# A change to a kernel

A Trainium2 kernel in raw Bass. Each change is traced through the code before it is run; then its result is given, and at the end why.

## The inputs

From the reference program:

~~~python
D_MODEL = 1024
BATCH = 1
SEQ = 512
DEPTH = 1
DEC_BATCH = 8
DEC_SEQ = 4
PAST_LEN = 1024
PAGE_SIZE = 128
D_CONV = D_MODEL // 2
CONV_GROUPS = 8
CONV_W = 3
N_HEADS = 4
HEAD_DK = 64
HEAD_DV = 2 * HEAD_DK
D_ATTN = N_HEADS * HEAD_DV
D_MIX = D_CONV + D_ATTN
D_IN = 3 * D_CONV + 3 * D_ATTN
N_MEM = 256
MEM_HEADS = 4
MEM_DH = D_MODEL // MEM_HEADS
D_FF = 2816
FFN_W = 3
REL_BUCKETS = 32
REL_MAX_EXACT = 16
REL_MAX_DIST = 128
Q_BLOCK = 128
EPS = 1e-6
NEG = -1e30
kernel_name = "hymba_conv_diffattn_decoder_step"
~~~

The reference program's inputs, by name, type and shape:

~~~text
x_prompt: float32 [1, 512, 1024]
x_sample: float32 [8, 4, 1024]
mem_prompt: float32 [1, 256, 1024]
cache_k: float32 [1, 80, 128, 4, 128]
cache_v: float32 [1, 80, 128, 4, 128]
page_table: int32 [8, 8]
state_conv_mix: float32 [1, 8, 2, 512]
state_conv_ffn: float32 [1, 8, 2, 5632]
cache_mem_k: float32 [1, 8, 256, 4, 256]
cache_mem_v: float32 [1, 8, 256, 4, 256]
rel_bias: float32 [32, 4]
norm_mix_w: float32 [1, 1024]
w_in: float32 [1, 1024, 3072]
conv_mix_w: float32 [1, 3, 512]
conv_mix_b: float32 [1, 512]
lambda_q1: float32 [1, 64]
lambda_k1: float32 [1, 64]
lambda_q2: float32 [1, 64]
lambda_k2: float32 [1, 64]
subln_w: float32 [1, 128]
w_out: float32 [1, 1024, 1024]
norm_cross_w: float32 [1, 1024]
norm_mem_w: float32 [1, 1024]
w_cq: float32 [1, 1024, 1024]
w_ckv: float32 [1, 1024, 2048]
w_co: float32 [1, 1024, 1024]
norm_ffn_w: float32 [1, 1024]
w_up: float32 [1, 1024, 5632]
conv_ffn_w: float32 [1, 3, 5632]
conv_ffn_b: float32 [1, 5632]
w_down: float32 [1, 2816, 1024]
norm_final_w: float32 [1024]
~~~

## The kernel

This version passes the check below. Parts that the changes do not touch are left out, as marked.

~~~python
from contextlib import ExitStack
import numpy as np
import concourse.bass as bass
from concourse import mybir
F32 = mybir.dt.float32
F32R = mybir.dt.float32r
I32 = mybir.dt.int32
ALU = mybir.AluOpType
ACT = mybir.ActivationFunctionType
AX = mybir.AxisListType
P = 128
D_MODEL, SEQ, DEC_BATCH, DEC_SEQ, PAST, PAGE = 1024, 512, 8, 4, 1024, 128
D_CONV, HEADS, DK, DV, N_MEM, D_FF, BUCKETS = 512, 4, 64, 128, 256, 2816, 32
# ... lines 14 to 16 left out
KT = D_MODEL // P
CT = D_CONV // P
FT = D_FF // P
HALF_P, HALF_S = SEQ // 2, DEC_BATCH * DEC_SEQ // 2
HALF = HALF_P + HALF_S
TOK = 2 * HALF
BLOCK = [0, P, HALF + HALF_S, HALF + HALF_S + P]
NPAGES = PAST // PAGE
GROUPS, GB = 2, 4
# ... lines 26 to 28 left out
PAGE_RING, C_PAGE_RING = 16, 8
# ... lines 30 to 67 left out
        tiles.append(dict(phase=phase, kind=kind, i=i, weight=weight, row0=row0, kt=rows // P,
                          col=col, first=all(w["phase"] != phase for w in tiles), n=len(tiles)))
# ... lines 70 to 76 left out
        for j, kind in enumerate(("gb", "gc", "u")):
# ... lines 78 to 86 left out
    for phase, kind, i in FFN_ORDER:
# ... lines 88 to 93 left out
TILES = make_tiles()
TILE = {(t["phase"], t["kind"], t["i"]): t["n"] for t in TILES}
def make_schedule():
# ... lines 97 to 108 left out
    tile("in", "q", 3)
    s += [("near",), ("q_blocks",)]
    fill = [("in", "k", h) for h in range(HEADS)] + [("in", "v", h) for h in range(HEADS)]
# ... lines 112 to 137 stand in the diff
    for u in range(len(units) + 4):
        tick = []
        if 0 <= u - 1 < len(units):
# ... lines 141 to 159 left out
    late = []
    for part in plan:
        f = fill.pop(0)
        tile(*f)
        if f[1] == "u":
            part = part + [("conv", f[2]), ("mix", f[2])]
# ... lines 166 to 173 stand in the diff
    for n, step in enumerate(ticks):
        if n == 3:
            s.append(("s_out", 1))
# ... lines 177 to 192 left out
        if step[0] == "p_score":
            s.extend(late[:1])
            late = late[1:]
# ... lines 196 to 198 left out
        tile(phase, "add" if phase == "out" else "mem", n)
# ... lines 200 to 216 left out
        if n == 0:
            s.append(("mem_out", KT - 1))
    s.append(("cq_blocks",))
# ... lines 220 to 228 stand in the diff
        if 1 <= j < 9:
            s.append(("c_mix", *units[j - 1]))
        if j < 8:
            s.append(("c_score", *units[j]))
        if 1 <= j < 9:
# ... lines 234 to 247 stand in the diff
            s += [("apply", "up", n - 1), ("squares", n - 1, "x")]
        if n in (4, 6):
            s.append(("state_in", (n - 4) // 2))
    s += [("apply", "up", KT - 1), ("squares", KT - 1, "x")]
    for phase, kind, n in FFN_ORDER:
# ... lines 253 to 273 left out
            break
    return s
SCHEDULE = make_schedule()
# ... lines 277 to 287 stand in the diff
           (0, 1): "F2", (1, 1): "F3", (2, 1): "T0", (3, 1): "T1", (4, 1): "S1"}
Y_ENGINE = {(i, j): "act" if (i + j) % 2 == 0 else "dve" for i in range(5) for j in range(2)}
def number_fills():
    count = dict(S0=0, S1=0, T0=0, T1=0, F0=0, F1=0, F2=0, F3=0)
    out, held = [], {}
    def use(slot):
        count[slot] += 1
        return slot, count[slot] - 1
    for step in SCHEDULE:
        kind = step[0]
        uses = [use(slot) for slot in FILLS.get(kind, [])]
# ... lines 299 to 308 stand in the diff
            uses = uses[:1]
        if kind == "s_pv":
            if step[2] == 0:
                held["s", step[1]] = use("S1")
            uses = [held["s", step[1]]]
        if kind in ("s_new", "s_norm"):
# ... lines 315 to 319 left out
        if kind in ("p_norm", "p_scale"):
# ... lines 321 to 338 left out
        if kind == "state_out":
            uses = [use("T0" if step[1] % 2 == 0 else "T1")]
        latest = {slot: n - 1 for slot, n in count.items()}
# ... lines 342 to 349 stand in the diff
def cross_page(g, cache, kt, b):
    return ((g * 2 + (cache == "v")) * 2 + kt) * GB + b
def build(nc, t):
    ctx = ExitStack()
    with ctx:
        sems = {}
        def sem(name):
            if name not in sems:
                sems[name] = ctx.enter_context(nc.semaphore(name))
            return sems[name]
        def sb(name, shape, dtype=F32, stack=ctx, side=None):
            return stack.enter_context(nc.sbuf_tensor(name, shape, dtype, side=side))
# ... lines 362 to 378 left out
        norm_area = sb("norm_area", [P, 7 * TOK])
        def lend(area, start, shape):
            n = int(np.prod(shape))
            v = area[:, start:start + n]
            if len(shape) == 1:
                return v
            names = " ".join(f"d{i}" for i in range(len(shape)))
            return v.rearrange(f"p ({names}) -> p {names}", **{f"d{i}": m for i, m in enumerate(shape)})
# ... lines 387 to 389 left out
        right = ExitStack()
        early_pages = [sb(f"early_pages{i}", [P, KT, TOK], F32, right, "right") for i in range(2)]
        right.close()
        right = ExitStack()
        b_hi = sb("b_hi", [P, KT, TOK], F32R, right, "right")
        b_lo = sb("b_lo", [P, KT, TOK], F32R, right, "right")
        right.close()
        right = ExitStack()
        c_hi = sb("c_hi", [P, KT, TOK], F32R, right, "right")
        c_lo = sb("c_lo", [P, KT, TOK], F32R, right, "right")
# ... lines 400 to 406 stand in the diff
        one = ExitStack()
        q_t = sb("q_t", [P, HEADS, TOK], F32, one)
        k_t = sb("k_t", [P, HEADS, TOK], F32, one)
        v_tok = sb("v_tok", [P, 5, HEADS * DV], F32, one)
# ... lines 411 to 418 left out
        turned = sb("turned", [P, 2 * GB * 4 * P], F32, one)
# ... lines 420 to 423 left out
        page_ids = sb("page_ids", [1, DEC_BATCH * NPAGES], I32, one)
        one.close()
        x_tok = lend(pages, 0, (4, D_MODEL))
        p_exp = lend(pages, 0, (2, 2, SEQ))
# ... lines 428 to 434 stand in the diff
        rel = turned[:, 1536 + DIST:1536 + DIST + HEADS]
        mem_tok = lend(turned, 0, (2, D_MODEL))
        mem_t = lend(turned, 2 * D_MODEL, (KT, N_MEM))
        mix_in = v_tok[:, 0, :]
        lams = lend(v_tok[:, 1, :], 0, (4, DK))
        gates = lend(norm_area, 0, (2, TOK))
# ... lines 441 to 446 left out
        k_out = o_sb
# ... lines 448 to 454 left out
        qc_rows = sb("qc_rows", [P, KT, DEC_BATCH, 32], F32, two)
        c_pages = sb("c_pages", [P, C_PAGE_RING, D_MODEL], F32, two)
# ... lines 457 to 474 left out
        proj = [ctx.enter_context(nc.psum_tensor(f"proj{i}", [P, 2, 512], F32)) for i in range(2)]
        score = ctx.enter_context(nc.psum_tensor("score", [P, 2, 512], F32))
        bank = {"S0": score[:, 0, :], "S1": score[:, 1, :]}
        for name in ("T0", "T1"):
            bank[name] = ctx.enter_context(nc.psum_tensor(name, [P, 512], F32))[:, :]
# ... lines 480 to 486 left out
        full = {s: sem(f"full_{s}") for s in ("S0", "S1", "T0", "T1", "F0", "F1", "F2", "F3")}
        free = {s: sem(f"free_{s}") for s in ("S0", "S1", "T0", "T1", "F0", "F1", "F2", "F3")}
        ready = {ph: sem(f"ready_{ph}") for ph in ("in", "mem", "cq", "up", "final")}
        def page(n):
            slot = n % PAGE_RING
            if slot >= 2 * GB:
                return pages[:, (slot - 2 * GB) * HEADS * DV:(slot - 2 * GB + 1) * HEADS * DV]
            area = early_pages[slot // GB][:, CT:KT, :].rearrange("p a b -> p (a b)")
            return area[:, slot % GB * HEADS * DV:(slot % GB + 1) * HEADS * DV]
        def wait_full(eng, use):
            eng.wait_ge(full[use[0]], use[1] + 1)
# ... lines 498 to 500 left out
        def wait_taken(eng, slot, n):
            eng.wait_ge(free[slot], n + 1)
        def wait_tile_out(eng, n):
            eng.wait_ge(tile_out[n % 2], n // 2 + 1)
        def free_dims(ap, start, dims):
            return bass.AP(ap.tensor, ap.offset + start, [list(ap.ap[0])] + [list(d) for d in dims])
# ... lines 507 to 539 left out
        use_of = {step: uses for step, uses, _ in NUMBERED}
        latest_at = {step: latest for step, _, latest in NUMBERED}
        attn_parts = {s: n for n, s in enumerate(s for s in SCHEDULE if s[0] in ("s_out", "p_out"))}
        LAST = len(TILES) - 1
        block = ctx.enter_context(nc.Block())
        @block.sync
        def _(sp):
            def load_weights(n):
# ... lines 548 to 550 left out
                if n >= W_RING:
                    sp.wait_ge(tile_done, n - W_RING + 1)
                src = t[w["weight"]][0, w["row0"]:w["row0"] + w["kt"] * P, w["col"]:w["col"] + P]
                sp.dma_start(w_raw[:, n % W_RING, 0:w["kt"], :],
                             src.rearrange("(k p) n -> p k n", p=P)).then_inc(w_loaded[n % W_RING], 16)
            def load_self(g, cache, kq):
                src = t["cache_k" if cache == "k" else "cache_v"]
                order = [(b, pg) for b in range(GB) for pg in range(2)]
                if cache == "v":
                    order = [(b, pg) for pg in range(2) for b in range(GB)]
                physical = []
# ... lines 562 to 568 stand in the diff
                    if before < 0:
                        if n == 2 * GB:
                            sp.wait_ge(free["T1"], use_of["x_in", 4][1][1] + 1)
                            sp.wait_ge(free["T0"], use_of["x_in", 4][0][1] + 1)
                    else:
# ... lines 574 to 585 stand in the diff
                for b in range(GB):
                    n = cross_page(g, cache, kt, b)
                    before = n - C_PAGE_RING
# ... lines 589 to 603 stand in the diff
                sp.dma_start(x_tok[:, i, :], xp[:, i, :]).then_inc(sem(f"x_loaded{i}"), 16)
            load_weights(0)
            sp.dma_start(x_tok_s[0:32, :], t["x_sample"].rearrange("b q c -> (b q) c")).then_inc(sem("x_loaded4"), 16)
            sp.dma_start(page_ids[:, :], t["page_table"].rearrange("(o b) n -> o (b n)", o=1)).then_inc(sem("ids_loaded"), 16)
            for n in range(1, 4):
                load_weights(n)
            sp.wait_ge(sem("ids_loaded"), 16)
# ... lines 611 to 614 left out
            for step, uses, latest in NUMBERED:
                kind, arg = step[0], step[1] if len(step) > 1 else None
                if kind == "tile":
                    load_weights(step[1] + 4)
                    if step[1] == TILE["cq", "cq", 0]:
                        sp.wait_ge(tile_done, MEM_FIRST + 1)
                        sp.wait_ge(sem("k_saved"), 128)
                        sp.wait_ge(sem("v_saved"), 32)
                        sp.wait_ge(sem("mix_saved"), 32)
                        load_cross(*cross_loads.pop(0))
                    if step[1] == TILE["cq", "cq", 3]:
                        load_cross(*cross_loads.pop(0))
                    if step[1] == CO_FIRST + 1:
                        sp.wait_ge(tile_done, CO_FIRST + 1)
                        sp.wait_ge(sem("mv_saved"), 16)
                        sp.wait_ge(sem("mk_saved0"), 16 * 4)
# ... lines 631 to 645 stand in the diff
                    for half in range(2):
                        wait_taken(sp, *use_of["y_out", arg, half][0])
                    if arg < 4:
                        sp.dma_start(t["out_y_prompt"][0, arg * P:(arg + 1) * P, :], y_out[arg]
# ... lines 650 to 789 left out
        def _(pe):
            def tile(n, latest, first_half):
# ... lines 792 to 799 left out
                for k in range(middle) if first_half else range(middle, w["kt"]):
# ... lines 801 to 815 left out
                    for a, (wt, act) in enumerate(((w_h, hi), (w_h, lo), (w_l, hi))):
                        for half in range(halves):
                            mm = pe.matmul(proj[n % 2][:, half, 0:width], wt,
# ... lines 819 to 822 left out
            def last_half(half):
# ... lines 824 to 827 left out
                for k in range(TILES[LAST]["kt"]):
# ... lines 829 to 833 left out
                    mm = pe.matmul(out, w_l, hi[:, k, cols], start=False, stop=(k == TILES[LAST]["kt"] - 1))
                mm.then_inc(tile_done if half else sem("last_half_done"), 1)
            def turn(use, parts):
                wait_empty(pe, use)
                for src, col in parts:
                    rows = src.shape[0]
                    width = int(np.prod(src.shape[1:]))
                    mm = pe.transpose(bank[use[0]][0:width, col:col + rows], src, ident[0:rows, 0:rows])
                mm.then_inc(full[use[0]], 1)
            for step, uses, latest in NUMBERED:
# ... lines 844 to 851 left out
                elif kind == "x_in":
                    pe.wait_ge(sem("ident_loaded"), 16)
                    pe.wait_ge(sem(f"x_loaded{arg}"), 16)
                    src = x_tok[:, arg, :] if arg < 4 else x_tok_s[0:32, :]
                    for j in range(2):
                        turn(uses[j], [(src[:, (4 * j + d) * P:(4 * j + d + 1) * P], d * P) for d in range(4)])
                elif kind == "norm":
                    m = norms.index(arg)
                    pe.wait_ge(sem("ones_set"), 1)
                    if arg == "final":
                        wait_empty(pe, uses[0])
                        pe.wait_ge(sem("sums_added"), KT * m + KT - 1)
                        for i in range(5):
                            first = BLOCK[i] if i < 4 else HALF_P
                            pe.wait_ge(sem("last_squared"), 1 if i < 2 else 2)
                            pe.matmul(bank["S0"][:, i:i + 1], sums[:, first:first + P], ones[:, 0:1], start=True, stop=False)
                            mm = pe.matmul(bank["S0"][:, i:i + 1], square[:, 1, first:first + P], ones[:, 0:1],
                                           start=False, stop=True)
                        mm.then_inc(full["S0"], 1)
# ... lines 871 to 877 left out
                elif kind == "bias":
# ... lines 879 to 881 left out
                    pe.matmul(bank["S0"][0:HEADS, 0:DIST], rel[0:BUCKETS + 1, :], onehot[0:BUCKETS + 1, :],
                              start=True, stop=True).then_inc(full["S0"], 1)
                elif kind in ("tile", "half_tile"):
                    tile(arg, latest, kind == "half_tile")
                elif kind in ("k_out", "v_out"):
                    wait_tile_out(pe, TILE["in", kind[0], arg])
                    if kind == "k_out":
                        turn(uses[0], [(block_cols(k_t, arg, i), i * P) for i in range(4)])
                        turn(uses[1], [(block_cols(k_t, arg, 4), 0)])
# ... lines 891 to 929 stand in the diff
                                           k_t[:, h, HALF_P:HALF + HALF_S], start=(h == 0), stop=(h == HEADS - 1))
                        mm.then_inc(full["S1"], 1)
                elif kind == "s_turn":
                    pe.wait_ge(sem("s_prob"), arg + 1)
                    turn(uses[0], [(s_sb[:, j * P:(j + 1) * P], j * P) for j in range(4)])
                    turn(uses[1], [(s_sb[:, (4 + j) * P:(5 + j) * P], j * P) for j in range(4)])
                    turn(uses[2], [(s_sb[:, PAST:PAST + 32], 0)])
                elif kind == "s_pv":
                    g, kq = step[1:]
                    if kq == 0:
                        wait_empty(pe, uses[0])
                        wait_taken(pe, *use_of["s_turn", g][1])
                        wait_taken(pe, *use_of["s_turn", g][2])
                        pe.wait_ge(sem("s_keys_zero"), 1)
                    for pg in range(2):
                        for b in range(GB):
                            n = self_page(g, "v", kq, b, pg)
                            pe.wait_ge(sem(f"page_loaded{n % PAGE_RING}"), 16 * (n // PAGE_RING + 1))
                            mm = pe.matmul(bank["S1"][32 * b:32 * b + 32, :], s_keys[:, (2 * kq + pg) * GB + b, :],
                                           page(n), start=(kq == 0 and pg == 0), stop=False,
                                           tile_position=(0, 32 * b))
                        mm.then_inc(sem("v_pages_read"), 1)
                elif kind == "s_new":
                    use = use_of["v_out", HEADS - 1][1]
                    wait_taken(pe, *use)
                    for b in range(GB):
                        mm = pe.matmul(bank["S1"][32 * b:32 * b + 32, :], s_keys[0:32, 8 * GB + b, :],
# ... lines 957 to 961 left out
                elif kind == "p_score":
# ... lines 963 to 966 left out
                    for half in range(i // 2 + 1):
                        first = half * HALF_P
                        width = min((i + 1) * P - first, HALF_P)
                        for c in range(2):
# ... lines 971 to 973 left out
                            mm = pe.matmul(bank[uses[c][0]][:, first:first + width], block_cols(q_t[rows, :, :], h, i),
# ... lines 975 to 983 left out
                elif kind == "p_pv":
# ... lines 985 to 991 left out
                    for j in range(i + 1):
                        mm = pe.matmul(bank["T1"][:, h * P:(h + 1) * P], p_keys[:, u % 2, j, :],
# ... lines 994 to 1008 left out
                elif kind == "mem_out":
                    wait_tile_out(pe, TILE["mem", "mem", arg])
                    src = mk_t[:, arg, :] if arg < KT else mv_t[:, arg % 2, :]
                    turn(uses[0], [(src[:, i * P:(i + 1) * P], i * P) for i in range(2)])
                elif kind == "c_score":
                    hp, i = step[1:]
                    if hp == 0 and i == 0:
                        for d in (KT - 2, KT - 1):
                            wait_tile_out(pe, TILE["cq", "cq", d])
                    wait_empty(pe, uses[0])
                    for h2 in range(2):
                        for d in range(2):
                            mm = pe.matmul(bank["S1"][:, h2 * N_MEM:(h2 + 1) * N_MEM],
                                           block_cols(qc_t, 2 * (2 * hp + h2) + d, i),
                                           mk_t[:, 2 * (2 * hp + h2) + d, :], start=(d == 0), stop=(d == 1))
                    mm.then_inc(full["S1"], 1)
                elif kind == "c_turn":
                    hp, i = step[1:]
                    v = 4 * hp + i
                    pe.wait_ge(sem("c_prob"), v + 1)
                    turn(uses[0], [(c_exp[:, v % 2, h2, kt * P:(kt + 1) * P], (2 * h2 + kt) * P)
                                   for h2 in range(2) for kt in range(2)])
                elif kind == "c_pv":
                    wait_taken(pe, *use_of["mem_out", 2 * KT - 1][0])
                    wait_taken(pe, *use_of["c_turn", 1, 3][0])
                    wait_empty(pe, uses[0])
                    for kt in range(2):
# ... lines 1036 to 1059 stand in the diff
                    pe.wait_ge(sem("cs_prob"), arg + 1)
                    turn(uses[0], [(c_s[:, kt * P:(kt + 1) * P], kt * P) for kt in range(2)])
                elif kind == "cs_pv":
                    g, kt = step[1:]
                    if kt == 0:
                        wait_empty(pe, uses[0])
                        wait_empty(pe, uses[1])
                        wait_taken(pe, *use_of["cs_turn", g][0])
                    for half in range(2):
                        for b in range(GB):
                            n = cross_page(g, "v", kt, b)
                            if half == 0:
                                pe.wait_ge(sem(f"c_page_loaded{n % C_PAGE_RING}"), 16 * (n // C_PAGE_RING + 1))
                            mm = pe.matmul(bank[uses[half][0]][32 * b:32 * b + 32, :], cs_keys[:, kt, 32 * b:32 * b + 32],
                                           c_pages[:, n % C_PAGE_RING, half * 512:(half + 1) * 512], start=(kt == 0), stop=(kt == 1),
                                           tile_position=(0, 32 * b))
                        if kt == 1:
                            mm.then_inc(full[uses[half][0]], 1)
                    if kt == 0:
                        mm.then_inc(sem("cv_pages_read"), 1)
# ... lines 1080 to 1101 left out
        def _(act):
# ... lines 1103 to 1133 left out
            for step, uses, latest in NUMBERED:
# ... lines 1135 to 1147 left out
                elif kind == "x_in":
                    wait_full(act, uses[0])
                    src = quads[uses[0][0]]
# ... lines 1151 to 1171 left out
                        wait_tile_out(act, TILE[phase, "add", step[1]])
# ... lines 1173 to 1223 left out
                elif kind == "bias":
                    wait_full(act, uses[0])
                    act.activation(dist_vec[0:HEADS, :], bank["S0"][0:HEADS, 0:DIST], ACT.Copy).then_inc(free["S0"], 1)
                elif kind == "tile":
# ... lines 1228 to 1233 left out
                    if w["kind"] == "mem":
# ... lines 1235 to 1239 left out
                        act.activation(dst, out[:, 0, 0:N_MEM], ACT.Copy).then_inc(tile_out[arg % 2], 1)
                elif kind == "k_out":
                    wait_full(act, uses[1])
                    if arg:
                        act.wait_ge(sem("k_saved"), 32 * arg)
                    act.activation(k_out_s, bank["T1"][0:32, 0:P], ACT.Copy).then_inc(free["T1"], 1)
                elif kind == "v_out":
# ... lines 1247 to 1256 stand in the diff
                                   ).then_inc(sem("s_exp"), 1)
                elif kind == "s_norm":
                    wait_full(act, uses[0])
# ... lines 1260 to 1266 left out
                    rstd_of(small[:, 9:10], small[:, 8:9], 1.0 / DV).then_inc(sem("s_rstd"), 1)
                    act.wait_ge(sem("s_row_scale"), arg + 1)
                    for h in range(HEADS):
                        cols = slice(h * P, (h + 1) * P)
                        ins = act.activation(o_sb[:, cols], bank["S1"][:, cols], ACT.Copy, scale=small[:, 10 + h:11 + h])
                        ins.then_inc(sem("act_side") if h < HEADS - 1 else free["S1"], 1)
# ... lines 1273 to 1312 left out
                elif kind == "mix_out":
                    wait_full(act, uses[0])
                    act.activation(mix_out[0:18, :], bank["S0"][0:18, :], ACT.Copy).then_inc(free["S0"], 1)
                elif kind == "mem_out":
                    wait_full(act, uses[0])
                    src = bank["T0"][:, 0:N_MEM].rearrange("p (i c) -> p i c", c=P)
                    if arg < KT:
                        if arg >= 2:
                            act.wait_ge(sem(f"mk_saved{arg % 2}"), 16 * (arg // 2))
                        act.activation(m_stage[:, arg % 2, :, :], src, ACT.Copy).then_inc(free["T0"], 1)
# ... lines 1323 to 1325 left out
                elif kind == "c_score":
                    v = 4 * step[1] + step[2]
                    act.wait_ge(sem("c_max"), v + 1)
                    for h2 in range(2):
                        col = 2 * (v % 2) + h2
                        act.activation(c_exp[:, v % 2, h2, :], bank["S1"][:, h2 * N_MEM:(h2 + 1) * N_MEM], ACT.Exp,
                                       bias=c_small[:, col:col + 1], accum_out=c_small[:, 4 + col:5 + col]
                                       ).then_inc(sem("act_side") if h2 == 0 else free["S1"], 1)
# ... lines 1334 to 1343 stand in the diff
                                   ).then_inc(sem("cs_exp"), 1)
                elif kind == "cs_turn":
                    wait_full(act, uses[0])
                    act.activation(cs_keys, bank["T0"][:, 0:N_MEM].rearrange("p (i c) -> p i c", c=P), ACT.Copy
                                   ).then_inc(free["T0"], 1)
                elif kind == "cs_out":
                    wait_full(act, uses[0])
                    ins = act.activation(o_cross[:, 0:512], bank["S0"], ACT.Copy)
                    ins.then_inc(free["S0"], 1)
# ... lines 1353 to 1359 left out
                elif step == ("state_in", 0):
                    wait_full(act, uses[0])
                    act.activation(f_prefix[:, 0:FT, :], bank["T0"][:, 0:FT * 16].rearrange("p (i c) -> p i c", c=16),
                                   ACT.Copy).then_inc(free["T0"], 1)
# ... lines 1364 to 1401 left out
        def _(dve):
# ... lines 1403 to 1406 left out
                ins.then_inc(sem("dve_step"), 1)
                dve.wait_ge(sem("dve_step"), chain[0])
            def side(ins):
                chain[0] += 1
                ins.then_inc(sem("dve_step"), 1)
            def settle():
                dve.wait_ge(sem("dve_step"), chain[0])
# ... lines 1414 to 1434 left out
            for step, uses, latest in NUMBERED:
# ... lines 1436 to 1450 left out
                elif kind == "x_in":
                    wait_full(dve, uses[1])
                    src = quads[uses[1][0]]
# ... lines 1454 to 1563 left out
                elif kind == "conv":
# ... lines 1565 to 1570 left out
                    wait_taken(dve, *use_of["setup_2",][1])
# ... lines 1572 to 1584 left out
                elif kind == "k_out":
                    wait_full(dve, uses[0])
                    if arg:
                        dve.wait_ge(sem("k_saved"), 32 * arg)
                    dve.tensor_copy(k_out, bank["T0"]).then_inc(free["T0"], 1)
# ... lines 1590 to 1602 stand in the diff
                        dve.wait_ge(sem("near_ready"), 2)
                    far = near_s[:, 0:1]
                    if kq < 3:
                        dve.tensor_scalar(s_sb[:, kq * 256:kq * 256 + 256], bank["S0"][:, 0:256], far, None, ALU.add
                                          ).then_inc(free["S0"], 1)
                    else:
                        side(dve.tensor_scalar(s_sb[:, 768:896], bank["S0"][:, 0:P], far, None, ALU.add))
                        dve.tensor_tensor(s_sb[:, 896:1024], bank["S0"][:, P:2 * P], near_s[:, 0:P], ALU.add
                                          ).then_inc(free["S0"], 1)
                        wait_full(dve, uses[1])
                        dve.wait_ge(sem("new_bias_ready"), 8)
                        dve.tensor_tensor(s_sb[:, PAST:PAST + 32], bank["S1"][:, 0:32], new_bias[:, g, :], ALU.add
# ... lines 1615 to 1622 stand in the diff
                    done(dve.tensor_tensor(small[:, 3:4], small[:, 2:3], lam_row[:, :], ALU.mult))
                    dve.tensor_scalar(s_sb, s_sb, small[:, 3:4], None, ALU.mult).then_inc(sem("s_prob"), 1)
                elif kind == "s_turn":
                    for j, use in enumerate(uses[:2]):
                        wait_full(dve, use)
                        src = bank[use[0]].rearrange("p (a r) -> p a r", r=32)
# ... lines 1629 to 1633 left out
                    src = bank["T0"][0:32, 0:P].rearrange("p (a r) -> p a r", r=32)
# ... lines 1635 to 1657 left out
                    dve.scalar_tensor_tensor(out=b_lo[:, CT:KT, cols], in0=quads["T0"], scalar=sub_w[:, 0:1],
                                             in1=b_hi[:, CT:KT, cols].bitcast(F32), op0=ALU.mult,
                                             op1=ALU.subtract).then_inc(free["T0"], 1)
# ... lines 1661 to 1683 left out
                    dve.tensor_tensor(o_blk.rearrange("p (h d) -> p h d", h=HEADS), quads["T1"],
                                      free_dims(small[:, 32:36], 0, [(1, HEADS), (0, DV)]), ALU.mult
                                      ).then_inc(free["T1"], 1)
# ... lines 1687 to 1710 left out
                elif kind == "c_mix":
                    v = 4 * step[1] + step[2]
                    wait_taken(dve, *use_of["c_score", step[1], step[2]][0])
                    r = c_small[:, 8 + 2 * (v % 2):10 + 2 * (v % 2)]
                    done(dve.reciprocal(r, c_small[:, 4 + 2 * (v % 2):6 + 2 * (v % 2)]))
                    for h2 in range(2):
                        e = c_exp[:, v % 2, h2, :]
                        ins = dve.tensor_scalar(e, e, r[:, h2:h2 + 1], None, ALU.mult)
                        side(ins) if h2 == 0 else ins.then_inc(sem("c_prob"), 1)
                elif kind == "c_turn":
                    wait_full(dve, uses[0])
                    hp, i = step[1:]
                    dve.tensor_copy(c_keys[:, 4 * hp:4 * hp + 4, i * P:(i + 1) * P], quads["T0"]).then_inc(free["T0"], 1)
                elif kind == "c_pv":
# ... lines 1725 to 1734 stand in the diff
                        wait_full(dve, uses[0])
                        dve.tensor_copy(c_s[:, kt * P:(kt + 1) * P], bank["S0"][:, 0:P]).then_inc(free["S0"], 1)
                elif kind == "cs_soft":
                    wait_taken(dve, *use_of["ck_score", arg, 1, 1][0])
# ... lines 1739 to 1742 left out
                elif kind == "cs_out":
                    wait_full(dve, uses[1])
                    dve.tensor_copy(o_cross[:, 512:1024], bank["T1"]).then_inc(free["T1"], 1)
# ... lines 1746 to 1758 left out
                    dve.tensor_copy(f_prefix[:, FT:2 * FT, :], bank["T1"][:, 0:FT * 16].rearrange("p (i c) -> p i c", c=16)
                                    ).then_inc(free["T1"], 1)
# ... lines 1761 to 1783 left out
                elif kind == "state_out":
                    if arg % 2:
                        wait_full(dve, uses[0])
                        dve.tensor_copy(f_rows[0:18, arg * 512:(arg + 1) * 512], bank["T1"][0:18, :]).then_inc(free["T1"], 1)
                elif kind == "last_half":
                    half, out = arg, proj[LAST % 2][:, arg, 0:HALF]
                    dve.wait_ge(tile_done if half else sem("last_half_done"), LAST + 1 if half else 1)
# ... lines 1791 to 1799 left out
_OUTS = [("y_prompt", (1, SEQ, D_MODEL)), ("y_sample", (DEC_BATCH, DEC_SEQ, D_MODEL)),
         ("k_prompt", (1, 1, SEQ, HEADS, 2 * DK)), ("v_prompt", (1, 1, SEQ, HEADS, DV)),
         ("k_sample", (1, DEC_BATCH, DEC_SEQ, HEADS, 2 * DK)), ("v_sample", (1, DEC_BATCH, DEC_SEQ, HEADS, DV)),
# ... lines 1803 to 1814 stand in the diff
    for name, a in given.items():
        arrays[f"in_{name}"] = a
        t[name] = nc.dram_tensor(f"in_{name}", a.shape, mybir.dt.from_np(a.dtype), kind="ExternalInput").ap()
    for name, shape in _OUTS:
        t[f"out_{name}"] = nc.dram_tensor(f"out_{name}", shape, F32, kind="ExternalOutput").ap()
# ... lines 1820 to 1823 left out
~~~

## The check

Each version is built for the chip and then run in the instruction-level simulator with its race detector on. The run must end, and the outputs must be finite and agree with the reference within bounds. A version can fail by a data race, a semaphore race, a deadlock, NaN or inf, wrong values, a read of memory that it has not written, or a refusal by the build. The simulator fills memory that was never written with NaN and refuses most reads of bytes that still belong to an earlier tile.

## Change 1, to the kernel above

~~~diff
--- before.py
+++ after.py
@@ -112,26 +112,18 @@
     fill += [("in", kind, c) for c in range(CT) for kind in ("gb", "gc", "u")]
     after = {("in", "k", h): [("k_out", h)] for h in range(HEADS)}
     after |= {("in", "v", h): [("v_out", h)] for h in range(HEADS)}
-    def turns(g, kq, hp, behind=None):
-        steps = []
-        for j in range(2):
-            steps.append(("k_turn", g, kq, hp, j))
-            if behind:
-                steps.append(("k_score", g, *behind, j))
-        return steps
     def keys(g, kq):
-        return turns(g, kq, 0, (kq - 1, 1) if kq else None) + turns(g, kq, 1, (kq, 0))
-    def scores(g, kq, hp):
-        return [("k_score", g, kq, hp, j) for j in range(2)]
+        return [("k_score", g, kq, h) for h in range(HEADS)]
     plan = [keys(0, kq) for kq in range(4)]
-    plan.append(scores(0, 3, 1) + turns(1, 0, 0) + turns(1, 0, 1) + [("s_soft", 0)])
-    plan.append([("s_turn", 0)] + scores(1, 0, 0) + [("s_pv", 0, 0)])
+    plan[3].append(("s_soft", 0))
+    plan.append(keys(1, 0))
+    plan.append([("s_turn", 0), ("s_pv", 0, 0)])
     plan.append([("s_pv", 0, 1)] + keys(1, 1))
     plan.append([("s_pv", 0, 2)] + keys(1, 2))
-    plan.append([("s_pv", 0, 3), ("s_new", 0)] + keys(1, 3) + [("s_norm", 0)])
-    plan.append(scores(1, 3, 1) + [("s_soft", 1)])
-    plan.append([("s_turn", 1), ("s_pv", 1, 0), ("s_pv", 1, 1)])
-    plan.append([("s_pv", 1, 2), ("s_out", 0), ("s_pv", 1, 3), ("s_new", 1), ("s_norm", 1)])
+    plan.append([("s_pv", 0, 3), ("s_new", 0)] + keys(1, 3) + [("s_norm", 0), ("s_soft", 1)])
+    plan.append([("s_turn", 1), ("s_pv", 1, 0)])
+    plan.append([("s_pv", 1, 1), ("s_pv", 1, 2)])
+    plan.append([("s_out", 0), ("s_pv", 1, 3), ("s_new", 1), ("s_norm", 1)])
     units = [(i, h) for i in range(SEQ // P) for h in range(HEADS)]
     half_at, fill_at = range(3, 17, 2), range(4, 18, 2)
     ticks = []
@@ -166,8 +158,7 @@
         if ("s_new", 0) in part:
             part = late + part
         else:
-            at = len(part) - 1 if part[-1][0] == "k_score" else 0
-            part = part[:at] + late + part[at:]
+            part = late + part
         late = list(after.get(f, []))
         s.extend(part)
     ticks.insert(0, "fill")
@@ -220,9 +211,7 @@
     units = [(hp, i) for hp in range(2) for i in range(4)]
     parts = []
     for g in range(GROUPS):
-        for kt in range(2):
-            parts += [[("ck_turn", g, kt, 0)], [("ck_score", g, kt, 0), ("ck_turn", g, kt, 1)],
-                      [("ck_score", g, kt, 1)]]
+        parts += [[("ck_score", g, kt, dh)] for kt in range(2) for dh in range(2)]
         parts[-1].append(("cs_soft", g))
         parts += [[("cs_turn", g), ("cs_pv", g, 0)], [("cs_pv", g, 1), ("cs_out", g)]]
     for j, part in enumerate(parts):
@@ -234,14 +223,15 @@
             s.append(("c_turn", *units[j - 1]))
         scores = [step for step in part if step[0] == "ck_score"]
         s += scores
+        if 8 <= j < 12:
+            s.append(("c_pv", 2 * j - 16))
         if 1 <= j < 9:
             s.append(("mem_out", KT + j - 1))
         if j < 8:
             tile("mem", "mem", KT + j)
         s += [step for step in part if step not in scores]
-        if 8 <= j < 15:
-            s.append(("c_pv", j - 8))
-    s.append(("c_pv", KT - 1))
+        if 8 <= j < 12:
+            s.append(("c_pv", 2 * j - 15))
     for n in range(KT):
         tile("co", "add", n)
         if n:
@@ -277,11 +267,11 @@
 HALVED = {step[1] for step in SCHEDULE if step[0] == "half_tile"}
 FILLS = {
     "setup": ["T0"], "setup_2": ["T0", "T1"], "norm": ["S0", "S1"], "bias": ["S0"],
-    "k_out": ["T0", "T1"], "v_out": ["T0", "T1"], "k_turn": ["T0", "T1"],
+    "k_out": ["T0", "T1"], "v_out": ["T0", "T1"],
     "s_turn": ["T0", "T1", "T0"], "p_score": ["S0", "S1"], "p_turn": ["T0"],
     "s_out": ["T0"], "p_out": ["T0"],
     "mem_in": ["S0", "S1", "S0", "S1"], "mix_out": ["S0"], "mem_out": ["T0"], "c_score": ["S1"],
-    "c_turn": ["T0"], "c_pv": ["S1"], "ck_turn": ["T0", "T1"] * 2,
+    "c_turn": ["T0"], "c_pv": ["S1"],
     "cs_turn": ["T0"],
 }
 Y_BANKS = {(0, 0): "T0", (1, 0): "T1", (2, 0): "S1", (3, 0): "F0", (4, 0): "F1",
@@ -299,10 +289,10 @@
         if kind == "x_in":
             uses = [use(slot) for slot in (("T0", "T1"), ("S0", "S1"))[step[1] % 2]]
         if kind == "k_score":
-            if step[3:] == (0, 0):
+            if step[3] == 0:
                 held["k"] = use("S0")
             uses = [held["k"]]
-            if step[2:] == (3, 1, 1):
+            if step[2:] == (3, 3):
                 uses.append(use("S1"))
         if kind == "norm" and step[1] in ("mem", "final"):
             count["S1"] -= 1
@@ -342,8 +332,8 @@
         out.append((step, uses, latest))
     return out
 NUMBERED = number_fills()
-PAGE_GROUPS = [(step[1], "k" if step[0] == "k_turn" else "v", step[2]) for step in SCHEDULE
-               if (step[0] == "k_turn" and step[3:] == (0, 0)) or step[0] == "s_pv"]
+PAGE_GROUPS = [(step[1], "k" if step[0] == "k_score" else "v", step[2]) for step in SCHEDULE
+               if (step[0] == "k_score" and step[3] == 0) or step[0] == "s_pv"]
 def self_page(g, cache, kq, b, pg):
     first = PAGE_GROUPS.index((g, cache, kq)) * 2 * GB
     return first + (pg * GB + b if cache == "v" else 2 * b + pg)
@@ -400,7 +390,6 @@
         right.close()
         right = ExitStack()
         c_keys = sb("c_keys", [P, HEADS * 2, SEQ], F32, right, "right")
-        c_turned = sb("c_turned", [P, GB, 4 * P], F32, right, "right")
         right.close()
         d_hi = sb("d_hi", [P, KT, TOK], F32R, ctx, "right")
         d_lo = sb("d_lo", [P, KT, TOK], F32R, ctx, "right")
@@ -428,7 +417,6 @@
         p_keys = lend(pages, 2048, (2, 4, P))
         o_blk = lend(pages, 3072, (HEADS * DV,))
         o_sq = lend(pages, 3584, (HEADS * DV,))
-        k_turned = lend(turned, 0, (2, GB, 4 * P))
         x_tok_s = lend(turned, 0, (D_MODEL,))
         packed = lend(turned, D_MODEL, (3, P))
         onehot = lend(turned, 1536, (DIST,))
@@ -562,7 +550,7 @@
                 for b, pg in order:
                     slot = (4 * g + b) * NPAGES + 2 * kq + pg
                     physical.append(sp.value_load(page_ids[0:1, slot:slot + 1], min_val=0,
-                                                  max_val=src.shape[1] - 1))
+                                                  max_val=src.shape[0] - 1))
                 for (b, pg), phys in zip(order, physical):
                     n = self_page(g, cache, kq, b, pg)
                     before = n - PAGE_RING
@@ -574,12 +562,11 @@
                         j, rest = divmod(before, 2 * GB)
                         bg, bc, bq = PAGE_GROUPS[j]
                         if bc == "k":
-                            use = use_of["k_turn", bg, bq, 1, rest // 4][rest // 2 % 2]
+                            use = use_of["k_score", bg, bq, HEADS - 1][0]
                             sp.wait_ge(full[use[0]], use[1] + 1)
                         else:
                             sp.wait_ge(sem("v_pages_read"), (bg * 4 + bq) * 2 + rest // GB + 1)
-                    sp.dma_start(page(n),
-                                 src[0, bass.ds(phys, 1), :, :, :].rearrange("a r h d -> (a r) (h d)")
+                    sp.dma_start(page(n), src[bass.ds(phys, 1), :, :].rearrange("a p c -> (a p) c")
                                  ).then_inc(sem(f"page_loaded{n % PAGE_RING}"), 16)
             def load_cross(g, cache, kt):
                 src = t["cache_mem_k" if cache == "k" else "cache_mem_v"]
@@ -589,15 +576,14 @@
                     if before >= 0:
                         bg, bv, bk = before // 16, before // 8 % 2, before // 4 % 2
                         if not bv:
-                            use = use_of["ck_turn", bg, bk, 1][b]
+                            use = use_of["ck_score", bg, bk, 1][0]
                             sp.wait_ge(full[use[0]], use[1] + 1)
                         elif bk == 0:
                             sp.wait_ge(sem("cv_pages_read"), bg + 1)
                         else:
                             use = use_of["cs_pv", bg, 1][1]
                             sp.wait_ge(full[use[0]], use[1] + 1)
-                    sp.dma_start(c_pages[:, n % C_PAGE_RING, :],
-                                 src[0, 4 * g + b, kt * P:(kt + 1) * P, :, :].rearrange("r h d -> r (h d)")
+                    sp.dma_start(c_pages[:, n % C_PAGE_RING, :], src[4 * g + b, kt, :, :]
                                  ).then_inc(sem(f"c_page_loaded{n % C_PAGE_RING}"), 16)
             xp = t["x_prompt"][0].rearrange("(i p) c -> p i c", p=P)
             for i in range(4):
@@ -631,15 +617,15 @@
                         sp.wait_ge(sem("mk_saved1"), 16 * 4)
                         sp.dma_start(f_rows[0:16, :], t["state_conv_ffn"][0].rearrange("b w c -> (b w) c")
                                      ).then_inc(sem("f_rows_loaded"), 16)
-                if (kind == "k_turn" and step[3:] == (0, 0)) or kind == "s_pv":
+                if (kind == "k_score" and step[3] == 0) or kind == "s_pv":
                     if self_loads:
                         load_self(*self_loads.pop(0))
-                if step == ("k_score", 1, 3, 1, 1):
+                if step == ("k_score", 1, 3, 3):
                     use = uses[0]
                     sp.wait_ge(full[use[0]], use[1] + 1)
                     sp.dma_start(mem_tok, t["mem_prompt"][0].rearrange("(i p) c -> p i c", p=P)
                                  ).then_inc(sem("mem_loaded"), 16)
-                if (kind == "ck_turn" and step[3] == 0) or kind == "cs_pv":
+                if (kind == "ck_score" and step[3] == 0) or kind == "cs_pv":
                     if cross_loads:
                         load_cross(*cross_loads.pop(0))
                 if kind == "y_out" and step[2] == 1:
@@ -891,39 +877,25 @@
                     else:
                         turn(uses[0], [(block_cols(gates, arg % 2, i), i * P) for i in range(4)])
                         turn(uses[1], [(block_cols(gates, arg % 2, 4), 0)])
-                elif kind == "k_turn":
-                    g, kq, hp, pair = step[1:]
-                    for j in range(2):
-                        b = 2 * pair + j
-                        if hp == 0:
-                            for pg in range(2):
-                                n = self_page(g, "k", kq, b, pg)
-                                pe.wait_ge(sem(f"page_loaded{n % PAGE_RING}"), 16 * (n // PAGE_RING + 1))
-                        parts = []
-                        for h2 in range(2):
-                            for pg in range(2):
-                                n = self_page(g, "k", kq, b, pg)
-                                h = 2 * hp + h2
-                                parts.append((page(n)[:, h * P:(h + 1) * P], (2 * h2 + pg) * P))
-                        turn(uses[j], parts)
                 elif kind == "k_score":
-                    g, kq, hp, h2 = step[1:]
-                    if hp == 0 and h2 == 0:
+                    g, kq, h = step[1:]
+                    if h == 0:
                         pe.wait_ge(sem("q_rows_ready"), 2 * HEADS)
                         wait_empty(pe, uses[0])
-                    half = (4 * g + kq) * 2 + hp
-                    for pair in range(2):
-                        for use in use_of["k_turn", g, kq, hp, pair]:
-                            wait_taken(pe, *use)
-                    h = 2 * hp + h2
                     for b in range(GB):
+                        first = self_page(g, "k", kq, b, 0)
+                        if h == 0:
+                            for n in (first, first + 1):
+                                pe.wait_ge(sem(f"page_loaded{n % PAGE_RING}"), 16 * (n // PAGE_RING + 1))
                         mm = pe.matmul(bank["S0"][32 * b:32 * b + 32, 0:2 * P], q_rows[:, h, GB * g + b, :],
-                                       k_turned[:, half % 2, b, h2 * 2 * P:(h2 + 1) * 2 * P],
+                                       free_dims(page(first), h * P, [(HEADS * P, 2), (1, P)]),
                                        start=(h == 0), stop=(h == HEADS - 1), tile_position=(0, 32 * b))
                     if h == HEADS - 1:
                         mm.then_inc(full["S0"], 1)
                     if len(uses) > 1:
                         wait_empty(pe, uses[1])
+                        for hh in range(HEADS):
+                            wait_tile_out(pe, TILE["in", "k", hh])
                         for h in range(HEADS):
                             mm = pe.matmul(bank["S1"][:, 0:32],
                                            q_rows[:, h, GB * g:GB * g + GB, :].rearrange("p b r -> p (b r)"),
@@ -1036,24 +1008,20 @@
                         mm = pe.matmul(bank["S1"], mv_tok[:, kt, arg * P:(arg + 1) * P], c_keys[:, arg // 2 * 2 + kt, :],
                                        start=(kt == 0), stop=(kt == 1))
                     mm.then_inc(full["S1"], 1)
-                elif kind == "ck_turn":
-                    g, kt, dh = step[1:]
-                    for b in range(GB):
-                        n = cross_page(g, "k", kt, b)
-                        pe.wait_ge(sem(f"c_page_loaded{n % C_PAGE_RING}"), 16 * (n // C_PAGE_RING + 1))
-                        turn(uses[b], [(c_pages[:, n % C_PAGE_RING, (4 * dh + d) * P:(4 * dh + d + 1) * P], d * P) for d in range(4)])
                 elif kind == "ck_score":
                     g, kt, dh = step[1:]
                     if dh == 0:
                         pe.wait_ge(sem("qc_rows_ready"), KT)
                         wait_empty(pe, uses[0])
-                    for use in use_of["ck_turn", g, kt, dh][2:]:
-                        wait_taken(pe, *use)
-                    for d in range(4):
                         for b in range(GB):
-                            mm = pe.matmul(bank["S0"][32 * b:32 * b + 32, 0:P], qc_rows[:, 4 * dh + d, GB * g + b, :],
-                                           c_turned[:, b, d * P:(d + 1) * P], start=(dh == 0 and d == 0),
-                                           stop=(dh == 1 and d == 3), tile_position=(0, 32 * b))
+                            n = cross_page(g, "k", kt, b)
+                            pe.wait_ge(sem(f"c_page_loaded{n % C_PAGE_RING}"), 16 * (n // C_PAGE_RING + 1))
+                    for d in range(4 * dh, 4 * dh + 4):
+                        for b in range(GB):
+                            slot = cross_page(g, "k", kt, b) % C_PAGE_RING
+                            mm = pe.matmul(bank["S0"][32 * b:32 * b + 32, 0:P], qc_rows[:, d, GB * g + b, :],
+                                           c_pages[:, slot, d * P:(d + 1) * P], start=(d == 0), stop=(d == KT - 1),
+                                           tile_position=(0, 32 * b))
                     if dh == 1:
                         mm.then_inc(full["S0"], 1)
                 elif kind == "cs_turn":
@@ -1247,10 +1215,6 @@
                     wait_full(act, uses[1])
                     act.activation(v_tok[0:32, 4, arg * P:(arg + 1) * P], bank["T1"][0:32, 0:P], ACT.Copy
                                    ).then_inc(free["T1"], 1)
-                elif kind == "k_turn":
-                    half = (4 * step[1] + step[2]) * 2 + step[3]
-                    wait_full(act, uses[0])
-                    act.activation(k_turned[:, half % 2, 2 * step[4], :], bank["T0"], ACT.Copy).then_inc(free["T0"], 1)
                 elif kind == "s_soft":
                     act.wait_ge(sem("s_max"), arg + 1)
                     act.activation(s_sb, s_sb, ACT.Exp, bias=small[:, 0:1], accum_out=small[:, 1:2]
@@ -1334,10 +1298,6 @@
                 elif kind == "c_pv":
                     wait_full(act, uses[0])
                     act.activation(prompt(a_hi[:, arg, :]), by_half(bank["S1"]), ACT.Copy).then_inc(sem("cross_hi"), 1)
-                elif kind == "ck_turn":
-                    for b in (0, 2):
-                        wait_full(act, uses[b])
-                        act.activation(c_turned[:, b, :], bank["T0"], ACT.Copy).then_inc(free["T0"], 1)
                 elif kind == "cs_soft":
                     act.wait_ge(sem("cs_max"), arg + 1)
                     act.activation(c_s, c_s, ACT.Exp, bias=c_small[:, 16:17], accum_out=c_small[:, 17:18]
@@ -1590,13 +1550,9 @@
                 elif kind == "v_out":
                     wait_full(dve, uses[0])
                     dve.tensor_copy(v_tok[:, 0:4, arg * P:(arg + 1) * P], quads["T0"]).then_inc(free["T0"], 1)
-                elif kind == "k_turn":
-                    half = (4 * step[1] + step[2]) * 2 + step[3]
-                    wait_full(dve, uses[1])
-                    dve.tensor_copy(k_turned[:, half % 2, 2 * step[4] + 1, :], bank["T1"]).then_inc(free["T1"], 1)
                 elif kind == "k_score":
-                    g, kq, hp, h2 = step[1:]
-                    if (hp, h2) != (1, 1):
+                    g, kq, h = step[1:]
+                    if h < HEADS - 1:
                         continue
                     wait_full(dve, uses[0])
                     if g == 0 and kq == 0:
@@ -1615,8 +1571,8 @@
                                           ).then_inc(free["S1"], 1)
                 elif kind == "s_soft":
                     settle()
-                    wait_taken(dve, *use_of["k_score", arg, 3, 1, 1][0])
-                    wait_taken(dve, *use_of["k_score", arg, 3, 1, 1][1])
+                    for use in use_of["k_score", arg, 3, HEADS - 1]:
+                        wait_taken(dve, *use)
                     dve.tensor_reduce(small[:, 0:1], s_sb, AX.X, ALU.max, negate=True).then_inc(sem("s_max"), 1)
                     dve.wait_ge(sem("s_exp"), arg + 1)
                     done(dve.reciprocal(small[:, 2:3], small[:, 1:2]))
@@ -1725,10 +1681,6 @@
                     dve.wait_ge(sem("cross_hi"), arg + 1)
                     dve.tensor_tensor(prompt(a_lo[:, arg, :]), by_half(bank["S1"]),
                                       prompt(a_hi[:, arg, :]).bitcast(F32), ALU.subtract).then_inc(free["S1"], 1)
-                elif kind == "ck_turn":
-                    for b in (1, 3):
-                        wait_full(dve, uses[b])
-                        dve.tensor_copy(c_turned[:, b, :], bank["T1"]).then_inc(free["T1"], 1)
                 elif kind == "ck_score":
                     g, kt, dh = step[1:]
                     if dh == 1:
@@ -1803,12 +1755,20 @@
          ("conv_mix_prompt", (1, 1, 2, D_CONV)), ("conv_mix_sample", (1, DEC_BATCH, 2, D_CONV)),
          ("conv_ffn_prompt", (1, 1, 2, 2 * D_FF)), ("conv_ffn_sample", (1, DEC_BATCH, 2, 2 * D_FF)),
          ("mem_k", (1, 1, N_MEM, HEADS, MEM_DH)), ("mem_v", (1, 1, N_MEM, HEADS, MEM_DH))]
+def laid_out(inputs):
+    a = {name: np.asarray(v) for name, v in inputs.items()}
+    a["cache_k"] = a["cache_k"][0].transpose(0, 3, 2, 1).reshape(-1, P, HEADS * P)
+    a["cache_v"] = a["cache_v"][0].reshape(-1, P, HEADS * DV)
+    k = a["cache_mem_k"][0].reshape(DEC_BATCH, 2, P, KT, P)
+    a["cache_mem_k"] = k.transpose(0, 1, 4, 3, 2).reshape(DEC_BATCH, 2, P, D_MODEL)
+    a["cache_mem_v"] = a["cache_mem_v"][0].reshape(DEC_BATCH, 2, P, D_MODEL)
+    return {name: np.ascontiguousarray(v) for name, v in a.items()}
 def kernel(**inputs):
     import concourse.bacc as bacc
     from concourse.bass_utils import run_bass_kernel_spmd
     nc = bacc.Bacc("TRN2", target_bir_lowering=False, num_devices=1)
     arrays, t = {}, {}
-    given = {name: np.ascontiguousarray(a) for name, a in inputs.items()}
+    given = laid_out(inputs)
     given["const_ident"] = np.eye(P, dtype=np.float32)
     given["const_onehot"] = bucket_onehot()
     given["const_rows"] = row_columns()
~~~

### Trace

1. The diff in order.
- `plan`: `k_turn` steps go; `keys(g, kq)` becomes four `k_score` steps; `keys(1, 0)` moves before `s_turn` of group 0; `s_soft` moves earlier.
- `late` insertion: always ahead of the part.
- Cross `parts`: `ck_turn` goes, leaving 6 parts per group; `c_pv` moves, two per trip for j = 8..11.
- `FILLS` and `number_fills`: T0/T1 uses of the turns go; `held["k"]` is keyed on `step[3] == 0`.
- `PAGE_GROUPS`: keyed on `k_score` with h = 0.
- `c_turned` and `k_turned` are removed.
- SP: `load_self` and `load_cross` get new source shapes and ring waits on `k_score` and `ck_score`; load triggers are renamed.
- PE: `k_score` and `ck_score` read `page(...)` and `c_pages` directly; four `wait_tile_out` are added.
- ACT and DVE: the turn copies go; `s_soft` waits use the new key.
- `laid_out` transposes the caches on the host.

2. Host layout. `transpose(0, 3, 2, 1).reshape(-1, P, HEADS * P)` makes row d, column h·128 + r, given the old AP order "a r h d". PE reads `free_dims(page(first), h * P, [(HEADS * P, 2), (1, P)])`, so partition d lines up with `q_rows`, and two blocks of 128 keys come from pages `first` and `first + 1`. Are these adjacent? `self_page` for k gives first + 2b + pg, so `first` is even. Slots 0..7 sit four to an area at 512-column steps: 4·512 = 2048 against 4·544 = 2176 columns. An even slot and its successor share an area. Slots 8..15 are consecutive in `pages`. The adjacency closes. The cross layout `transpose(0, 1, 4, 3, 2)` puts d within its 128-block on partitions and column (index of that 128-block)·128 + r, which matches `c_pages[:, slot, d * P:(d + 1) * P]`.

3. Page ring. Group j+2 waits on `full` of `use_of["k_score", bg, bq, HEADS - 1][0]`, incremented on the last matmul of h = 3. TensorE matmuls complete in program order, by the Trainium skill's page "TensorE: Matmul & The Clock Gate", so all reads of these pages are finished. The four `k_score` steps stand together in a part, so SP blocking at h = 0 withholds nothing that they need. For cross pages, `ck_score` with dh = 1 raises S0 `full` after d = 7, again the last read of the slots. The page loads are also awaited once per page at h = 0 or dh = 0. These close.

4. Accumulation. S0 rows 32b..32b+31 take start at h = 0 and stop at h = 3, each b in its own quadrant. For ck, `start=(d == 0)` and `stop=(d == KT - 1)` give one group across dh = 0 and 1. `c_pv` uses S1 and so does `c_score`, so the step put behind `ck_score` does not touch the open S0 group. Closed.

5. New `wait_tile_out(pe, TILE["in", "k", hh])` in `k_score` (0, 3, 3). Could tile k3 lie behind it? `fill` begins k0..k3, and part 3 calls `tile(*f)` with k3 before `s.extend(part)`. Tile k3 is therefore already issued by PE. It closes.

6. `s_sb` across groups. New order: part 3 ends with `("s_soft", 0)`; part 4 is tile v0, `k_out` 3, `keys(1, 0)`; part 5 is tile v1, `v_out` 0, `s_turn` 0. On DVE, `s_soft` 0 ends with `dve.tensor_scalar(s_sb, s_sb, small[:, 3:4], ...)` and s_prob = 1. Then `k_score` (1, 0, 3) waits only for S0 `full` and writes `s_sb[:, 0:256]`. The names carry no group index. Has PE read the probabilities by then? PE reads them in `s_turn` 0, which follows `k_score` (1, 0, 3) in PE's own order, so that `full` says nothing of the read.

7. Is that pair raced or ordered? `s_turn` 0 needs T0 empty, whose preceding fill is `v_out` 0; DVE frees it with `dve.tensor_copy(v_tok[:, 0:4, ...]).then_inc(free["T0"], 1)`, after its `k_score` write on the same FIFO. The read thus comes after the overwrite: keys 0..255 of group 0 carry raw scores of group 1. This is a value fault, seen only when the outputs are compared. The earlier scale and the overwrite are two DVE writes of the same bytes with no semaphore between them. Whether the detector objects to such a pair is not shown, so a race report stays a smaller possibility.

8. Cross loop, first trips. j = 0: `c_score` (0, 0), `ck_score` (0, 0, 0), tile mem 8. j = 1: `c_turn` (0, 0), `ck_score` (0, 0, 1), then `mem_out` 8. Nothing of `c_pv` yet, as `8 <= j < 12` is false. j = 4: `mem_out` 11, then `cs_turn` 0 and `cs_pv` (0, 0).

9. Trip j = 8, with KT = 8. `c_turn` gets units[7] = (1, 3). The part is `ck_score` (1, 1, 0). Next the added line `s.append(("c_pv", 2 * j - 16))` gives `c_pv` 0. Only then does `if 1 <= j < 9: s.append(("mem_out", KT + j - 1))` give `mem_out` 15. After it the second added line gives `c_pv` 1.

10. What does PE wait for at `c_pv` 0? Its first line is `wait_taken(pe, *use_of["mem_out", 2 * KT - 1][0])`, without a condition on `arg`. 2·KT − 1 = 15, the step just found to lie behind it. `FILLS["mem_out"]` is `["T0"]`; call its use number N. `wait_taken` asks free["T0"] >= N + 1. T0 fills 0..N−1 precede `c_pv` 0 in the schedule, and their evacuations raise free["T0"] to N at most.

11. Can something else supply the missing increment? The increment for N is ACT's `act.activation(m_stage...).then_inc(free["T0"], 1)` or its v counterpart in the left-out lines, behind `wait_full(act, uses[0])`. That `full["T0"]` comes from PE's `turn` in the `mem_out` 15 step, which PE reaches only after `c_pv` 0. PE runs one stream in `NUMBERED` order. Later T0 users, such as `cs_turn` 1 at j = 10, are also filled by PE. Nothing frees T0 ahead of its fill in the printed lines. PE waits for ACT, and ACT waits for PE.

12. Did the old order meet the wait? It put `("c_pv", j - 8)` last in the trip, so `mem_out` 15 preceded `c_pv` 0. The moved step loses exactly this order. The other wait, `c_turn` (1, 3), is met, since it is appended before `c_pv` 0.

13. Remaining places. The j = 11 trip emits `c_pv` 6 and 7, so all eight are issued. Removing `c_turned` and `k_turned` only frees space. `max_val=src.shape[0] - 1` fits the 3-D source. The matmul's 2 × 128 moving pattern against a flat 256-column output covers equal element counts and lies inside one bank.

14. Weighing. The T0 wait at `c_pv` 0 can be met on no schedule, so the run should not end. The overwrite of `s_sb` is equally certain but would show as wrong outputs only in a run that finishes. A detector complaint about the DVE writes in step 7 would come earlier but is uncertain. The forecast is a hang, with PE stuck at `c_pv` 0 before `mem_out` 15.

Verdict before the run: it deadlocks (chance of passing: 2 in 100).

### Result

The version failed with a data race.

~~~text
RaceCondition: Single-core race (core 0)
WRITE(norm_area) without proper synchronization with prior op WRITE(norm_area) which is DVE instruction #63, but this WRITE is only synchronized with DVE instructions through #62.
Prior Instruction I-11921 : DVE TensorScalarPtr wait:S[dve_step]>=8 out=[dt.float32@norm_area_set+1088:[[3808, 128], [1, 1056]]] in=[dt.float32@norm_area_set+1088:[[3808, 128], [1, 1056]], dt.float32@small_set+3:[[72, 128], [1, 1]]] op0=AluOpType.mult reverse0=False op1=AluOpType.bypass reverse1=False apply_transpose=False is_tensor_scalar_addr=False is_scalar_tensor_tensor=False is_tensor_tensor_scan=False negate_second_output=False  update:S[s_prob]++1
Current Instruction I-11930 : DVE TensorScalarPtr wait:S[full_S0]>=9 out=[dt.float32@norm_area_set+1088:[[3808, 128], [1, 256]]] in=[dt.float32@score_set:[[1024, 128], [1, 256]], dt.float32@near_s_set:[[132, 128], [1, 1]]] op0=AluOpType.add reverse0=False op1=AluOpType.bypass reverse1=False apply_transpose=False is_tensor_scalar_addr=False is_scalar_tensor_tensor=False is_tensor_tensor_scan=False negate_second_output=False  update:S[free_S0]++1
~~~

## Trying a fix

Steps 6 and 7 found it: I-11921 is `s_soft` 0, I-11930 `k_score` (1, 0, 3). `s_turn` 0 must come first. Steps 9 to 11 hold for `c_pv` 0. Likewise `k_score` (1, 3, 3) needs S1, which `s_norm` 0 frees only afterwards.

~~~diff
--- before.py
+++ after.py
@@ -117,9 +117,9 @@
     plan = [keys(0, kq) for kq in range(4)]
     plan[3].append(("s_soft", 0))
-    plan.append(keys(1, 0))
-    plan.append([("s_turn", 0), ("s_pv", 0, 0)])
+    plan.append([("s_turn", 0)] + keys(1, 0))
+    plan.append([("s_pv", 0, 0)])
     plan.append([("s_pv", 0, 1)] + keys(1, 1))
     plan.append([("s_pv", 0, 2)] + keys(1, 2))
-    plan.append([("s_pv", 0, 3), ("s_new", 0)] + keys(1, 3) + [("s_norm", 0), ("s_soft", 1)])
+    plan.append([("s_pv", 0, 3), ("s_new", 0), ("s_norm", 0)] + keys(1, 3) + [("s_soft", 1)])
     plan.append([("s_turn", 1), ("s_pv", 1, 0)])
     plan.append([("s_pv", 1, 1), ("s_pv", 1, 2)])
@@ -224,8 +224,8 @@
         scores = [step for step in part if step[0] == "ck_score"]
         s += scores
+        if 1 <= j < 9:
+            s.append(("mem_out", KT + j - 1))
         if 8 <= j < 12:
             s.append(("c_pv", 2 * j - 16))
-        if 1 <= j < 9:
-            s.append(("mem_out", KT + j - 1))
         if j < 8:
             tile("mem", "mem", KT + j)
~~~

PE now reads `s_sb` before it fills S0 for group 1, so DVE's overwrite follows both the scale and the read. `s_norm` 0 frees S1 before `k_score` (1, 3, 3), and `mem_out` 15 precedes `c_pv` 0. The order in `PAGE_GROUPS` and the twelve parts stay the same. The remaining risk is an aliased buffer or a wait in left-out lines that the earlier `s_turn` 0 or the moved `s_norm` 0 meets; it seems moderate. Chance of passing: 77 in 100.

The patched version passed the check.

The run confirms the three reorderings together (not run on a chip); it tests no hunk alone, so the two suspected hangs are unproven. The patch cures the fault by order. The scores still read `page(first)` and `c_pages` directly. Given up: group 1's first scores no longer overlap `s_soft` 0, the last block's scores no longer stand between `s_new` 0 and `s_norm` 0, and `c_pv` 0 follows `mem_out` 15.

## Why change 1 failed

For two DVE writes of the same bytes, the check wants an explicit drain between them or a semaphore path from the first's completion to a wait on DVE at or before the second. The check's message says only that the second write was synchronized with DVE instructions through #62, while the first is #63. Before the change PE supplied the path: it waited at `pe.wait_ge(sem("s_prob"), arg + 1)` in `s_turn` 0 before raising the S0 count that DVE awaits.

The likely hangs follow a second rule: a wait must not stand in an engine's stream ahead of a step of that same engine without which the wait cannot be met. The misplaced order of `s_turn` 0 is wrong on a chip as well, since by step 7 that step reads bytes that group 1 has already overwritten.

The trace in hindsight. Step 7 named the pair of DVE writes but left the detector's view open, and step 14 ranked it below a later hang. Both were wrong that the overwrite would show only in the compared outputs: the detector stopped the run at the overwriting instruction. The code gave a hint: `done` and `settle` wait on `dve_step` within DVE itself, so the kernel does not treat queue order as completion. The pair is also met long before the cross loop.

The hang of steps 9 to 12 agrees with the code, though no run shows it. The patched version lacks it: both `c_pv` steps of trip j = 8 now stand after `mem_out` 15.

For the self-attention scores step 4 looked only at S0 and missed another likely cycle (not run). With `keys(1, 3) + [("s_norm", 0), ...]`, PE waits in `k_score` (1, 3, 3) for S1 to be empty, and ACT frees it in `s_norm` 0 after `s_row_scale`. DVE would sit in that `k_score` waiting for S1 to fill; that DVE raises `s_row_scale` in its own `s_norm` step is likely, but the line is left out. The patched version moves `s_norm` 0 ahead. This cycle stands before the cross loop, so step 14's forecast of PE stuck at `c_pv` 0 likely named the wrong place even for the hang.

To carry over. When a step that overwrites a shared buffer is moved ahead of the step whose wait consumed the earlier write's semaphore, check that the overwriting instruction's own waits, or earlier waits in its engine's stream, still cover that write, even when both writes are on DVE. Rank such a gap by where it stands in the instruction stream.
